# A change to a kernel

A Trainium2 kernel in raw Bass. Each change is traced through the code before it is run; then its result is given, and at the end why.

## The inputs

From the reference program:

~~~python
D_MODEL = 1024
BATCH = 1
SEQ = 256
DEPTH = 2
CHUNK = 64
SB_BLOCK = 128
EPS = 1e-6
GLA_HEADS = 4
GLA_HEAD_K = 64
GLA_HEAD_V = 128
GLA_DK = GLA_HEADS * GLA_HEAD_K
GLA_DV = GLA_HEADS * GLA_HEAD_V
GLA_GATE_RANK = 16
GLA_GATE_NORMALIZER = 16.0
SB_HEADS = 8
SB_HEAD_DIM = 64
SB_D = SB_HEADS * SB_HEAD_DIM
MIX_WIDTH = GLA_DV + SB_D
IN_WIDTH = 2 * GLA_DK + 2 * GLA_DV + GLA_GATE_RANK + 3 * SB_D
CONV_WIDTH = 31
D_FF = -(-8 * D_MODEL // (3 * 256)) * 256
N_EVEN = (DEPTH + 1) // 2
N_ODD = DEPTH // 2
DEPTH_2 = 1
RET_HEADS = 4
RET_QK_DIM = 256
RET_V_DIM = 256
RET_QK = RET_HEADS * RET_QK_DIM
RET_V = RET_HEADS * RET_V_DIM
POOL_WINDOWS = (2, 4, 8, 16)
POOL_GROUPS = 4
POOL_GROUP_DIM = 256
POOL_WIDTH = POOL_GROUPS * POOL_GROUP_DIM
N_BRANCH = 2
IN_WIDTH_2 = 2 * RET_QK + 2 * RET_V + POOL_WIDTH + N_BRANCH * D_MODEL
D_FF_2 = 2816
ROPE_BASE = 10000.0
NORM_EPS = 1e-6
FFN_RES_WEIGHT = 0.5
_drawn_inputs = setup_inputs
def setup_inputs(seed=0):
    out = dict(first_inputs(seed))
    for name, value in second_inputs(seed + 1).items():
        if name != "x":
            out[name + "_2"] = value
    return out
def setup_inputs(seed=0):
    import zlib
    import numpy as np
    out = dict(_drawn_inputs(seed))
    spreads = {}
    factors = {'hy_sb_q_norm': 4.607,
     'hy_sb_k_norm': 5.044,
     'cv_b_pw1': 5.343,
     'cv_ln_b': 5.667,
     'cv_b_pw2': 3.514,
     'norm_ffn1_2': 8.0,
     'norm_mix_2': 5.706,
     'gate_bias_2': 8.0,
     'pool_scale_2': 25.351,
     'norm_ffn2_2': 29.088,
     'norm_final_2': 8.269}
    for name, (base, spread) in spreads.items():
        noise = np.random.default_rng([zlib.crc32(name.encode()), seed]).standard_normal(out[name].shape)
        drawn = base * np.exp(spread * noise) if base else spread * noise
        out[name] = __import__('jax').numpy.asarray(drawn.astype(out[name].dtype))
    for name, factor in factors.items():
        out[name] = (out[name] * factor).astype(out[name].dtype)
    return out
~~~

## The kernel

This version passes the check below. Parts that the changes do not touch are left out, as marked.

~~~python
from contextlib import ExitStack
import concourse.bass as bass
from concourse import mybir
P = 128
D = 1024
T = 256
FC = 11
FAST = 8
UC = 2048
R = 4
S = 4
PIECES = {0: 4, 1: 2, 2: 2}
# ... lines 13 to 25 left out
class Signals:
# ... lines 27 to 36 left out
    def up(self, name, *key, by=1):
        n = self.made[name] = self.made.get(name, 0) + by
        if key:
            assert self.counting or self.value[name, key] == n
            self.value[name, key] = n
        return self.sem(name), by
    def at(self, name, *key):
        name, key = self.same.get((name, key), (name, key))
        if self.counting:
            return self.sem(name), self.value.get((name, key), 1)
        return self.sem(name), self.value[name, key]
    def last(self, name):
        return self.sem(name), self.made[name]
    def alias(self, name, key, other, other_key):
        self.same[name, key] = other, other_key
class Banks:
    def __init__(self, signals):
        self.s, self.of, self.before = signals, {}, {}
# ... lines 55 to 57 left out
    def take(self, b, *key):
        self.of[key], self.before[key] = b, self.uses[b]
        self.uses[b] += 1
        return b
# ... lines 62 to 64 left out
    def room(self, *key):
        return self.s.sem(f"empty{self.of[key]}"), self.before[key]
    def full(self, *key):
        return self.s.up(f"full{self.of[key]}", *key)
    def filled(self, *key):
        return self.s.at(f"full{self.of[key]}", *key)
    def empty(self, *key):
        name = f"empty{self.of[key]}"
        self.s.value[name, key] = self.before[key] + 1
        return self.s.sem(name), 1
# ... lines 75 to 78 left out
        self.engine, self.met = engine, {}
    def wait_ge(self, sem, value):
        if self.met.get(sem.name, 0) < value:
            self.met[sem.name] = value
            self.engine.wait_ge(sem, value)
# ... lines 84 to 88 left out
def build(nc, xin, wst, wg, wg2, cst, par, brow, cosin, rmask, pmat, dft, w_dw, b_dw, out):
    NU = wst.shape[0]
    assert NU == sum(UNITS.values())
    with ExitStack() as ctx:
        def sb(name, shape, dt=F32):
            return ctx.enter_context(nc.sbuf_tensor(name, shape, dt))
        sig = Signals(nc, ctx)
        banks = Banks(sig)
        raw = sb("raw", [P, R, UC])
        whi = sb("whi", [P, S, UC], F32R)
        wlo = sb("wlo", [P, S, UC], F32R)
# ... lines 100 to 109 left out
        AR = sb("AR", [P, 14080])
# ... lines 111 to 113 left out
        ps = [ctx.enter_context(nc.psum_tensor(f"ps{i}", [P, 512], F32)) for i in range(8)]
# ... lines 115 to 118 left out
        rstd, ss = st[:, 0:2], st[:, 2:4]
        junk = AR[:, 13056:14080]
# ... lines 121 to 138 left out
        def tcols(t):
            return slice(P * t, P * t + P)
# ... lines 141 to 149 left out
        def hi(e, q, v):
            if v < NU:
                q.wait_ge(*sig.at("raw%d" % (v % R), v))
                if v >= S:
                    q.wait_ge(*sig.at("used", v - S))
                e.copy(whi[:, v % S, :], raw[:, v % R, :]).then_inc(*sig.up("hi", v))
        def lo(e, q, v):
            if v < NU:
                q.wait_ge(*sig.at("hi", v))
                if v >= S:
                    q.wait_ge(*sig.at("used", v - S))
# ... lines 161 to 165 left out
        def hi_piece(e, q, v, n, k):
            q.wait_ge(*sig.at(f"raw{v}_{k}", v, k))
            s, cols = piece(v, n, k)
            e.copy(whi[:, s, cols], raw[:, s, cols]).then_inc(*sig.up("hi_piece", v, k))
        def lo_piece(e, q, v, n, k):
            s, cols = piece(v, n, k)
# ... lines 172 to 176 left out
        def lo_quarter(e, q, v, k, ready="hi"):
            q.wait_ge(*sig.at(ready, v))
            if v >= S:
                q.wait_ge(*sig.at("used", v - S))
            cols = slice(UC // 4 * k, UC // 4 * k + UC // 4)
            e.scalar_tensor_tensor(out=wlo[:, v % S, cols], in0=raw[:, v % R, cols], scalar=1.0,
                                   in1=whi[:, v % S, cols].bitcast(F32), op0=ALU.mult,
                                   op1=ALU.subtract).then_inc(*sig.up("lo", v) if k == 3 else sig.up("lo_quarter", v, k))
        def hi_half(e, q, v, k):
# ... lines 186 to 188 left out
            if v >= S:
                q.wait_ge(*sig.at("used", v - S))
            cols = slice(UC // 2 * k, UC // 2 * k + UC // 2)
            e.copy(whi[:, v % S, cols], raw[:, v % R, cols]).then_inc(*sig.up("hi", v) if k else sig.up("hi_half", v))
        def mm3(e, o, ah, al, bh, bl, start, stop, skip=False):
            e.matmul(o, ah, bh, start=start, stop=False, skip_group_check=skip)
            e.matmul(o, ah, bl, start=False, stop=False, skip_group_check=skip)
            return e.matmul(o, al, bh, start=False, stop=stop, skip_group_check=skip)
        def mm(e, o, a, b, start=True, stop=True, skip=False):
            return e.matmul(o, a, b, start=start, stop=stop, skip_group_check=skip)
        def tr(e, o, i):
            return e.transpose(o, i, ident[0:i.shape[0], 0:i.shape[0]])
        def h_at(stage, t, half):
            if stage is None:
                return sig.at(f"x{t}{half}", 0)
            if stage == "bp2":
                return sig.at("h_bias", t, half)
            return banks.emptied("acc", stage, t, half)
        def turn_x(e, q, name, after, t, half, src=None, to="x", ready=None):
            b = banks.take_turn(to, name, t, half)
            q.wait_ge(*banks.room(to, name, t, half))
            q.wait_ge(*(ready or h_at(after, t, half)))
# ... lines 211 to 214 left out
            last.then_inc(*banks.full(to, name, t, half))
        def quarter(e, q, key, u, t, j, b, lh, ll, ready):
            if j == 0:
                banks.take(b, key, t)
                q.wait_ge(*banks.room(key, t))
            q.wait_ge(*ready(t, j))
            for k in range(4):
                q.wait_ge(*(sig.at("lo_piece", u + j, k // 2) if u + j in PIECES else lo_at(u + j)))
                kk = 4 * j + k
                s = (u + j) % S
                last = mm3(e, ps[b][:, :], lh[:, kk, tcols(t)], ll[:, kk, tcols(t)], whi[:, s, 512 * k:512 * k + 512],
                           wlo[:, s, 512 * k:512 * k + 512], kk == 0, kk == 7)
            if j == 1:
                last.then_inc(*banks.full(key, t))
                if t == 1:
                    sig.alias("used", (u + 1,), f"full{b}", (key, t))
            elif t == 1:
                last.then_inc(*sig.up("used", u))
        def x_of(name):
            return lambda t, j: banks.emptied("x", name, t, j)
        def chunk(e, q, key, u, ready, bank=(4, 5), lh=xh, ll=xl):
            for t in range(2):
                for j in range(2):
                    quarter(e, q, key, u, t, j, bank[t], lh, ll, ready)
        def out_part(e, q, stage, u, t, k0, lh, ll, acc, first=False, last=False, high=None, low=None):
            q.wait_ge(*(sig.at("hi", u) if low else lo_at(u)))
            if first:
                for half in range(2):
                    banks.take(acc[half], "acc", stage, t, half)
                    q.wait_ge(*banks.room("acc", stage, t, half))
            parts = [(k, half, slice(1024 * k + 512 * half, 1024 * k + 512 * half + 512)) for k in range(2)
                     for half in range(2)]
            if low and first:
                for k, half, c in parts:
                    q.wait_ge(*(high if k else sig.at("first_silu", 0)))
                    mm(e, ps[acc[half]][:, :], lh[:, k0 + k, tcols(t)], whi[:, u % S, c], k == 0, False)
                for k, half, c in parts[0:2]:
                    q.wait_ge(*sig.at("lo_quarter", u, half))
                    mm(e, ps[acc[half]][:, :], lh[:, k0 + k, tcols(t)], wlo[:, u % S, c], False, False)
                q.wait_ge(*low)
                for k, half, c in parts:
                    mm(e, ps[acc[half]][:, :], ll[:, k0 + k, tcols(t)], whi[:, u % S, c], False, False)
                q.wait_ge(*lo_at(u))
                for k, half, c in parts[2:4]:
                    end = mm(e, ps[acc[half]][:, :], lh[:, k0 + k, tcols(t)], wlo[:, u % S, c], False, False)
            elif low:
                q.wait_ge(*high)
                for k, half, c in parts:
                    mm(e, ps[acc[half]][:, :], lh[:, k0 + k, tcols(t)], whi[:, u % S, c], False, False)
                q.wait_ge(*low)
                for k, half, c in parts:
                    mm(e, ps[acc[half]][:, :], ll[:, k0 + k, tcols(t)], whi[:, u % S, c], False, False)
# ... lines 267 to 278 stand in the diff
                    sig.alias("used", (u,), f"full{acc[1]}", ("acc", stage, t, 1))
            elif t == 1:
                end.then_inc(*sig.up("used", u))
        ACC = ((0, 1), (2, 3))
        def xh_at(name, t, half):
            return sig.at("first_high", 0) if (name, t, half) == ("mix0", 0, 0) else sig.at("xh", name, t, half)
        def norm_act(e, q, name, after, t, x_free=None):
            for half in range(2):
                norm_half_act(e, q, name, t, half, x_free)
            norm_square(e, q, name, after, t)
        def norm_half_act(e, q, name, t, half, x_free=None):
            q.wait_ge(*banks.filled("x", name, t, half))
            if x_free:
                q.wait_ge(*x_free)
            b = banks.of["x", name, t, half]
            for i in range(4):
                k = 4 * half + i
                last = e.activation(xh[:, k, tcols(t)], ps[b][:, 128 * i:128 * i + 128], ACT.Copy, bias=0.0,
                                    scale=parm(name, k))
            last.then_inc(*sig.up("xh", name, t, half))
        def norm_square(e, q, name, after, t):
            for half in range(2):
                q.wait_ge(*h_at(after, t, half))
            if "sumsq" in sig.made:
                q.wait_ge(*sig.last("sumsq"))
            e.activation(junk, h[:, t, :], ACT.Square, bias=0.0, scale=1.0,
                         accum_out=ss[:, t:t + 1]).then_inc(*sig.up("sumsq", name, t))
        def norm_half_dve(e, q, name, t, half):
            q.wait_ge(*xh_at(name, t, half))
            b = banks.of["x", name, t, half]
            for i in range(4):
                k = 4 * half + i
                last = e.scalar_tensor_tensor(out=xl[:, k, tcols(t)], in0=ps[b][:, 128 * i:128 * i + 128],
                                              scalar=parm(name, k), in1=xh[:, k, tcols(t)].bitcast(F32), op0=ALU.mult,
                                              op1=ALU.subtract)
            last.then_inc(*banks.empty("x", name, t, half))
        def norm_var(e, q, name, t):
            q.wait_ge(*sig.at("sumsq", name, t))
            e.tensor_scalar(rstd[:, t:t + 1], ss[:, t:t + 1], 1.0 / D, EPS, ALU.mult,
                            ALU.add).then_inc(*sig.up("var", name, t))
# ... lines 319 to 324 left out
        def norm_pool(e, q, name, t):
            q.wait_ge(*sig.at("var", name, t))
            root(e, q, rstd[:, t:t + 1], 1, "rstd", name, t)
        def residual(e, q, stage, before, t, acc, combined=None):
            q.wait_ge(*banks.filled("acc", stage, t, 1))
            for half in range(2):
                cols = slice(512 * half, 512 * half + 512)
                q.wait_ge(*(sig.at("combined", combined, t, half) if combined else h_at(before, t, half)))
                e.tensor_tensor(h[:, t, cols], ps[acc[half]][:, :], h[:, t, cols], ALU.add).then_inc(*banks.empty("acc", stage, t, half))
        def split_turned_act(e, q, to, name, t, half, dh, gain=None, y_free=None):
# ... lines 335 to 338 left out
            if gain is None:
                a = e.activation(dh[:, 4 * half:4 * half + 4, tcols(t)],
                                 ps[b][:, :].rearrange("p (k c) -> p k c", k=4), ACT.Copy, bias=0.0, scale=1.0)
            else:
                for i in range(4):
                    a = e.activation(dh[:, 4 * half + i, tcols(t)], ps[b][:, 128 * i:128 * i + 128], ACT.Copy, bias=0.0,
                                     scale=gain)
            a.then_inc(*sig.up("turned_hi", to, name, t, half))
        def split_turned_dve(e, q, to, name, t, half, dh, dl, gain=None):
            q.wait_ge(*sig.at("turned_hi", to, name, t, half))
            b = banks.of[to, name, t, half]
            if gain is None:
                at = (slice(None), slice(4 * half, 4 * half + 4), tcols(t))
                d = e.tensor_tensor(dl[at], ps[b][:, :].rearrange("p (k c) -> p k c", k=4), dh[at].bitcast(F32),
                                    ALU.subtract)
            else:
                for i in range(4):
                    at = (slice(None), 4 * half + i, tcols(t))
# ... lines 357 to 359 left out
        FF = {"ffn0": ("ff0", 1.0, "hy", "mix1", "mix0"), "ffn1": ("ff1", 1.0, "cv", "n1", "mix1"),
              "n1": ("ffa", 0.5, "ffn1", "nm", "ffn1"), "n2": ("ffb", 0.5, "ret", None, "ret")}
# ... lines 362 to 374 left out
        def tensor_hidden(e, q, f, j):
            b = banks.take(7 if 0 < j <= FAST else 6, "hid", f, j)
            q.wait_ge(*banks.room("hid", f, j))
# ... lines 378 to 381 left out
            last.then_inc(*banks.full("hid", f, j))
        def tensor_fast(e, q, f, u, j, products):
            s = u % S
            b11, t1, b21, b22 = (slice(512 * k, 512 * k + 512) for k in range(4))
            for p in products:
# ... lines 387 to 389 left out
                if j == 0:
                    banks.take(b, "fast", f, p)
                    q.wait_ge(*banks.room("fast", f, p))
# ... lines 393 to 400 left out
                if j == FAST - 1:
                    last.then_inc(*banks.full("fast", f, p))
                elif p == 6:
                    last.then_inc(*sig.up("used", u))
# ... lines 405 to 451 left out
        def scalar_gate_ffn(e, q, f, j, t):
            key = f"{f}_in{j}"
            q.wait_ge(*banks.filled(key, t))
            q.wait_ge(*sig.at("rstd", f, t))
            if j:
                q.wait_ge(*sig.at("hid", f, j - 1, t))
            e.activation(sil[:, t, :], ps[banks.of[key, t]][:, 0:256], ACT.Silu, bias=0.0,
                         scale=rstd[:, t:t + 1]).then_inc(*sig.up("sil", f, j, t))
        def scalar_hidden(e, q, f, j):
            q.wait_ge(*banks.filled("hid", f, j))
            q.wait_ge(*sig.at("used", ff_down(U[FF[f][0]], FAST - 2 if j < FAST + 2 else FAST - 1)))
            k0 = 2 * (j % 4)
            e.activation(yh[:, k0:k0 + 2, :], halves(banks.of["hid", f, j]), ACT.Copy, bias=0.0,
                         scale=1.0).then_inc(*sig.up("yh", f, j))
        def scalar_turned(e, q, f, j):
# ... lines 467 to 476 left out
            if j >= 2:
                q.wait_ge(*sig.at("used", ff_down(U[FF[f][0]], j - 2)))
# ... lines 479 to 484 left out
        def scalar_mixed(e, q, f, j):
            v = ff_down(U[FF[f][0]], j)
            q.wait_ge(*sig.at("mixed", v, 3))
            q.wait_ge(*(sig.at("used", ff_down(U[FF[f][0]], j - 1)) if j else sig.at("y_free", FF[f][4])))
            e.copy(mixh, mix).then_inc(*sig.up("mixed_hi", v))
        def scalar_ffn(e, q, f):
# ... lines 491 to 518 left out
            e.activation(fastw[0], ps[FAST_BANK[0]][:, :], ACT.Copy, bias=0.0, scale=1.0).then_inc(*banks.empty("fast", f, 0))
# ... lines 520 to 543 left out
        def vector_gate_ffn(e, q, f, j, t):
# ... lines 545 to 547 left out
            q.wait_ge(*sig.at("rstd", f, t))
            if weight != 1.0:
                scale = st[:, 92 + t:93 + t]
                if j == 0:
                    e.tensor_scalar(scale, rstd[:, t:t + 1], weight, None, ALU.mult).then_inc(*sig.up("scale", f, t))
# ... lines 553 to 560 left out
        def vector_hidden(e, q, f, j):
            k0 = 2 * (j % 4)
# ... lines 563 to 599 left out
        def vector_combine(e, q, f, steps):
            before = FF[f][2]
            c0, c1 = fastw
            def product(p):
                return ps[FAST_BANK[p]][:, :]
            def part(t, half):
                q.wait_ge(*h_at(before, t, half))
                q.wait_ge(*banks.filled("x", f, t, half))
                q.wait_ge(*sig.at("sumsq", f, t))
                return h[:, t, 512 * half:512 * half + 512]
            for step in steps:
                if step == 0:
                    q.wait_ge(*banks.filled("fast", f, 1))
                    o = part(0, 0)
                    e.tensor_tensor(o, product(1), o, ALU.add).then_inc(*banks.empty("fast", f, 1))
                if step == 1:
# ... lines 616 to 618 left out
                    e.tensor_tensor(o, o, c0, ALU.add).then_inc(*sig.up("combined", f, 0, 0))
                    q.wait_ge(*sig.at("combined", f, 0, 0))
                    q.wait_ge(*banks.filled("fast", f, 5))
                    e.tensor_tensor(c0, product(5), c0, ALU.add).then_inc(*banks.empty("fast", f, 5))
                    q.wait_ge(*banks.emptied("fast", f, 5))
                    q.wait_ge(*banks.filled("fast", f, 6))
                    e.tensor_tensor(c1, product(6), c0, ALU.add).then_inc(*banks.empty("fast", f, 6))
                if step == 2:
                    q.wait_ge(*banks.emptied("fast", f, 6))
                    q.wait_ge(*banks.filled("fast", f, 4))
                    e.tensor_tensor(c0, product(4), c0, ALU.add).then_inc(*sig.up("v"))
                    o = part(1, 0)
                    e.tensor_tensor(o, o, c1, ALU.add).then_inc(*sig.up("v"))
                    o = part(1, 1)
                    e.tensor_tensor(o, o, c1, ALU.add).then_inc(*sig.up("v"))
                    q.wait_ge(*sig.last("v"))
                    o = part(0, 1)
                    e.tensor_tensor(o, o, c0, ALU.add).then_inc(*sig.up("v"))
# ... lines 637 to 641 left out
                    e.tensor_tensor(o, product(4), o, ALU.add).then_inc(*banks.empty("fast", f, 4))
# ... lines 643 to 646 left out
                    e.tensor_tensor(o, product(2), o, ALU.add).then_inc(*banks.empty("fast", f, 2))
# ... lines 648 to 716 left out
        def gpsimd_ffn(e, q, f):
# ... lines 718 to 720 left out
            for j in range(FAST):
# ... lines 722 to 725 left out
                e.tensor_tensor(s1, a21, a22, ALU.add).then_inc(*sig.up("sum1", f, j))
# ... lines 727 to 757 left out
        def tensor_heads(e, q, name, t):
            b = banks.take_turn("turned", name, t)
            q.wait_ge(*banks.room("turned", name, t))
# ... lines 761 to 763 left out
            last.then_inc(*banks.full("turned", name, t))
        def scalar_heads(e, q, name, t):
            q.wait_ge(*banks.filled(name, t))
            q.wait_ge(*sig.at("rstd", "mix0", t))
            if name == "sk":
                q.wait_ge(*sig.at("heads", "sq", t))
            e.activation(sqn[:, t, :], ps[banks.of[name, t]][:, :], ACT.Copy, bias=0.0,
                         scale=rstd[:, t:t + 1]).then_inc(*banks.empty(name, t))
        def vector_heads(e, q, name, t):
# ... lines 773 to 777 left out
            e.tensor_reduce(s8, tp.rearrange("p (h d) -> p h d", h=8), AXX, ALU.add).then_inc(*sig.up("v"))
            q.wait_ge(*sig.last("v"))
            e.tensor_scalar(s8, s8, 1.0 / 64, EPS, ALU.mult, ALU.add).then_inc(*sig.up("heads_var", name, t))
# ... lines 781 to 796 left out
        def scalar_plain(e, q, name, t):
            q.wait_ge(*banks.filled(name, t))
            e.activation(PLAIN[name][:, t, :], ps[4 + t][:, :], ACT.Copy, bias=0.0,
                         scale=rstd[:, t:t + 1]).then_inc(*banks.empty(name, t))
        def tensor_gate_rank(e, q):
            b = banks.take_turn("glT")
            q.wait_ge(*banks.room("glT"))
# ... lines 804 to 814 left out
            last.then_inc(*banks.full("glT"))
        def scalar_gate_rank(e, q):
            q.wait_ge(*banks.filled("glT"))
            q.wait_ge(*sig.last("sumsq"))
            e.activation(glT, ps[banks.of["glT",]][:, 0:256], ACT.Copy, bias=0.0, scale=1.0).then_inc(*banks.empty("glT"))
        def tensor_gate_log(e, q):
            b = banks.take_turn("gate_log")
            q.wait_ge(*banks.room("gate_log"))
# ... lines 823 to 826 left out
            last.then_inc(*banks.full("gate_log"))
        def vector_gate_log(e, q):
# ... lines 829 to 831 left out
            for t in range(2):
                q.wait_ge(*sig.at("rstd", "mix0", t))
# ... lines 834 to 836 left out
        def scalar_gate_log(e, q):
# ... lines 838 to 840 left out
            e.activation(e1, la2, ACT.Abs, bias=0.0, scale=1.0).then_inc(*sig.up("a"))
            q.wait_ge(*sig.last("a"))
            e.activation(e1, e1, ACT.Exp, bias=0.0, scale=-1.0).then_inc(*sig.up("a"))
            q.wait_ge(*sig.last("a"))
            e.activation(e1, e1, ACT.Ln, bias=1.0, scale=1.0).then_inc(*sig.up("gate_ln", 0))
# ... lines 846 to 849 left out
        def tensor_decays(e, q):
            b = banks.take_turn("rest")
            q.wait_ge(*banks.room("rest"))
# ... lines 853 to 855 left out
            last.then_inc(*banks.full("rest"))
            b = banks.take_turn("decay")
            q.wait_ge(*banks.room("decay"))
# ... lines 859 to 862 left out
            last.then_inc(*banks.full("decay"))
        def scalar_decays(e, q):
            q.wait_ge(*banks.filled("rest"))
            q.wait_ge(*sig.at("log_a", 0))
            e.activation(e1, ps[banks.of["rest",]][:, :], ACT.Exp, bias=0.0, scale=1.0 / 16).then_inc(*banks.empty("rest"))
# ... lines 868 to 872 left out
        def tensor_z_scores(e, q, pair):
            heads = (2 * pair, 2 * pair + 1)
            for i in heads:
                banks.take(i % 2, "z", i)
                q.wait_ge(*banks.room("z", i))
# ... lines 878 to 880 left out
            for s0, t0 in ((0, 0), (128, 128)):
                for i in heads:
                    rows = slice(64 * (i % 2), 64 * (i % 2) + 64)
                    last = mm(e, ps[i % 2][:, t0 + s0:t0 + s0 + 256 - t0], skT[rows, pair, s0:s0 + 128], sqT[rows, pair, t0:256])
                    if s0:
                        last.then_inc(*banks.full("z", i))
        def scalar_z_scores(e, q, i):
# ... lines 888 to 893 left out
            e.activation(w, ps[i % 2][:, 0:384], ACT.Abs, bias=0.0, scale=1.0).then_inc(*sig.up("a"))
            q.wait_ge(*sig.last("a"))
            e.activation(w, w, ACT.Exp, bias=0.0, scale=-1.0).then_inc(*sig.up("a"))
            q.wait_ge(*sig.last("a"))
            e.activation(w, w, ACT.Ln, bias=1.0, scale=1.0).then_inc(*sig.up("z_ln", i))
# ... lines 899 to 921 left out
        def tensor_z_between(e, q, i):
            bt = ps[i % 2]
            banks.take(i % 2, "between", i)
            q.wait_ge(*banks.room("between", i))
# ... lines 926 to 931 left out
            last.then_inc(*banks.full("between", i))
        def vector_z_between(e, q, i):
            ls, kp, w = zbufs[i % 2]
            q.wait_ge(*banks.filled("between", i))
            e.tensor_tensor(w, ls, ps[i % 2][:, 0:384], ALU.add).then_inc(*banks.empty("between", i))
        def scalar_z_between(e, q, i):
            w = zbufs[i % 2][2]
            q.wait_ge(*banks.emptied("between", i))
            e.activation(w, w, ACT.Exp, bias=0.0, scale=1.0).then_inc(*sig.up("z_exp", i))
# ... lines 941 to 944 left out
        def tensor_z_values(e, q, pair):
            heads = (2 * pair, 2 * pair + 1)
            bk, c0 = 2 + pair // 2, 256 * (pair % 2)
            if pair % 2 == 0:
                banks.take(bk, "sb", pair // 2)
                q.wait_ge(*banks.room("sb", pair // 2))
# ... lines 951 to 959 left out
            last.then_inc(*(banks.full("sb", pair // 2) if pair % 2 else sig.up("z_read", pair)))
# ... lines 961 to 969 left out
        def tensor_turn_q(e, q):
            b = banks.take_turn("gqT")
            q.wait_ge(*banks.room("gqT"))
# ... lines 973 to 978 left out
            last.then_inc(*banks.full("gqT"))
# ... lines 980 to 989 left out
        def tensor_state(e, q, t):
            bank = [banks.take_turn("update", 2 * t + c) for c in range(2)]
            for c in range(2):
                q.wait_ge(*banks.room("update", 2 * t + c))
# ... lines 994 to 1106 left out
            tensor_low(e, q, 1, 0, (2, 3)).then_inc(*sig.up("used", 0))
# ... lines 1108 to 1486 left out
        def freq_at(c, m):
            if c == 0:
                b, c0, group = (6, 7, 3)[m], 0, m
            else:
                b, c0, group = (None, (6, 7), (4, 5))[c][m // 2], 256 * (m % 2), m // 2
            return b, c0, group
        def tensor_forward(e, q, c):
            at, n = CH[c]
            for t in range(2):
                for j in range(at // 256, (at + n) // 256):
                    q.wait_ge(*sig.at("u_lo", j, t))
                for m in range(3):
                    b, c0, group = freq_at(c, m)
                    first = m == 0 or freq_at(c, m - 1)[2] != group
# ... lines 1501 to 1509 left out
        def tensor_last_forward(e, q, t, ms):
# ... lines 1511 to 1513 left out
            for m in ms:
                b, c0, group = freq_at(2, m)
                first = m == 0 or freq_at(2, m - 1)[2] != group
# ... lines 1517 to 1524 left out
            for m in ms:
                b, c0, group = freq_at(2, m)
# ... lines 1527 to 1584 left out
        def scalar_freq(e, q, c, parts=(0, 1, 2)):
# ... lines 1586 to 1596 left out
        def vector_freq(e, q, c, parts=(0, 1, 2)):
# ... lines 1598 to 1613 left out
        def vector_stats(e, q, t, part):
            c = max(0, part - 1)
            b, c0 = conv_bank(t, c), 256 if part == 1 else 0
            q.wait_ge(*banks.filled("conv", t, c))
            e.bn_stats(bn[:, t, 6 * part:6 * part + 6], ps[b][:, c0:c0 + 256]).then_inc(*sig.up("bn", t, part))
        def vector_moments(e, q, t):
            for part in range(4):
                q.wait_ge(*sig.at("bn", t, part))
            e.bn_aggr(mv[:, 2 * t:2 * t + 2], bn[:, t, :]).then_inc(*sig.up("v"))
            q.wait_ge(*sig.last("v"))
            e.tensor_scalar(mv[:, 2 * t + 1:2 * t + 2], mv[:, 2 * t + 1:2 * t + 2], EPS, None,
                            ALU.add).then_inc(*sig.up("ln_var", t))
# ... lines 1626 to 1634 left out
        def scalar_normed(e, q, t, c):
# ... lines 1636 to 1638 left out
            for part in range(4):
                q.wait_ge(*sig.at("bn", t, part))
            e.activation(xn[:, t, at:at + n], ps[conv_bank(t, c)][:, 0:n], ACT.Identity, bias=st[:, 88 + t:89 + t],
                         scale=mv[:, 2 * t + 1:2 * t + 2]).then_inc(*banks.empty("conv", t, c))
        def tensor_normed(e, q, t, half):
            b = (4, 6)[t] + half
            banks.take(b, "normed", t, half)
            q.wait_ge(*banks.room("normed", t, half))
# ... lines 1647 to 1651 left out
            last.then_inc(*banks.full("normed", t, half))
        def scalar_silu(e, q, t, c):
# ... lines 1654 to 1657 left out
            if (t, c) == (0, 1):
                for g in range(2):
                    q.wait_ge(*banks.filled("freq", 2, g))
                for k in (0, 1):
                    d = e.activation(yh[:, k, tcols(0)], ps[b][:, P * k:P * k + P], ACT.Silu, scale=parm("ln_g", k),
                                     bias=parm("ln_b", k))
                    d.then_inc(*(sig.up("act_hi", 0, 1) if k else sig.up("first_silu", 0)))
                for k in (0, 1):
                    d = e.activation(act[:, k, tcols(0)], ps[b][:, P * k:P * k + P], ACT.Silu, scale=parm("ln_g", k),
                                     bias=parm("ln_b", k))
# ... lines 1668 to 1687 left out
        def tensor_conv(e, q):
            x = x_of("mix1")
            for j in range(4):
                u = U["pw1"] + 2 * j
                for t in range(2):
                    banks.take(4 + t, "pw1", j, t)
                    for i in range(2):
                        if i == 0:
                            q.wait_ge(*banks.room("pw1", j, t))
# ... lines 1697 to 1703 left out
                        if i == 1:
                            last.then_inc(*banks.full("pw1", j, t))
                        elif t == 1:
                            last.then_inc(*sig.up("used", u))
# ... lines 1708 to 1852 left out
        def gpsimd_conv(e, q):
            norm_pool(e, q, "mix1", 1)
            q.wait_ge(*sig.at("ld_bp2", 0))
            for t in range(2):
                for half in range(2):
                    cols = slice(512 * half, 512 * half + 512)
                    q.wait_ge(*h_at("ffn0", t, half))
                    q.wait_ge(*banks.emptied("x", "mix1", t, half))
                    q.wait_ge(*sig.at("sumsq", "mix1", t))
                    e.tensor_tensor(h[:, t, cols], h[:, t, cols], bp2[:, cols], ALU.add).then_inc(*sig.up("h_bias", t, half))
# ... lines 1863 to 1884 left out
        def tensor_pooled(e, q, g):
            b = banks.take_turn("pooled", g)
            q.wait_ge(*banks.room("pooled", g))
# ... lines 1888 to 1890 left out
            for c in (2 * g, 2 * g + 1):
                o = 256 * (c % 2)
                cols = slice(P * c, P * c + P)
                mm(e, ps[b][:, o:o + 256], vn[:, 0, cols], pm[:, g, 0:256], start=c % 2 == 0, stop=False, skip=True)
                last = mm(e, ps[b][:, o + 128:o + 256], vn[:, 1, cols], pm[:, g, 256:384], start=False, stop=True, skip=True)
            last.then_inc(*banks.full("pooled", g))
# ... lines 1897 to 1905 left out
        def scalar_copied(e, q, key, j, t):
            q.wait_ge(*banks.filled(key, t))
            q.wait_ge(*sig.at("rstd", "nm", t))
            if key in ("v0", "v1"):
                q.wait_ge(*banks.filled("pooled", 3))
            e.activation(vn[:, t, 512 * j:512 * j + 512], ps[banks.of[key, t]][:, :], ACT.Copy, bias=0.0,
                         scale=rstd[:, t:t + 1]).then_inc(*banks.empty(key, t))
        def vector_gate(e, q, which, j, t):
# ... lines 1914 to 1916 left out
            q.wait_ge(*sig.at("rstd", "nm", t))
# ... lines 1918 to 1920 left out
            e.scalar_tensor_tensor(out=dst[:, t, 512 * j:512 * j + 512], in0=ps[4 + t][:, :], scalar=rstd[:, t:t + 1],
                                   in1=gb[:, 1024 * which + 512 * j:1024 * which + 512 * j + 512], op0=ALU.mult,
                                   op1=ALU.add).then_inc(*banks.empty(key, t))
        def scalar_gate(e, q, which, j, t):
            g = (merged if which else sig0)[:, t, 512 * j:512 * j + 512]
            q.wait_ge(*banks.emptied(f"g{which}{j}", t))
            e.activation(g, g, ACT.Sigmoid, bias=0.0, scale=1.0).then_inc(*sig.up("gate_sig", which, j, t))
# ... lines 1928 to 1932 left out
        def vector_merge(e, q, j, t):
# ... lines 1934 to 1939 left out
            e.tensor_tensor(m, m, s, ALU.add).then_inc(*sig.up("merged", j, t))
# ... lines 1941 to 1955 left out
        def vector_rotary(e, q, key, before, t):
# ... lines 1957 to 1964 left out
            q.wait_ge(*sig.at("rstd", "nm", t))
# ... lines 1966 to 1978 left out
            e.tensor_tensor(o[:, :, 1, :], o[:, :, 1, :], w, ALU.add).then_inc(*sig.up("rotated", key, t))
        def tensor_rotary_turn(e, q, key, t):
            b = banks.take_turn("rot", key, t)
            q.wait_ge(*banks.room("rot", key, t))
# ... lines 1983 to 1985 left out
            last.then_inc(*banks.full("rot", key, t))
# ... lines 1987 to 1993 left out
        def tensor_ret_scores(e, q, i):
            hh, b = 2 * (i % 2), i % 2
            banks.take(b, "sc", i)
            q.wait_ge(*banks.room("sc", i))
# ... lines 1998 to 2004 left out
            last.then_inc(*banks.full("sc", i))
# ... lines 2006 to 2013 left out
        def tensor_ret_values(e, q, i):
            vc = slice(256 * i, 256 * i + 256)
            s, c0 = sc[i % 2], 256 * (i % 2)
            if i % 2 == 0:
                for t in range(2):
                    banks.take(2 + t, "pv", t, i // 2)
                    q.wait_ge(*banks.room("pv", t, i // 2))
# ... lines 2021 to 2024 left out
            mm(e, ps[3][:, c0:c0 + 256], s[:, 256:384], vn[:, 1, vc], start=False,
               stop=True).then_inc(*(banks.full("pv", 1, i // 2) if i % 2 else sig.up("pv", i)))
# ... lines 2027 to 2033 left out
        def vector_ret_norm(e, q, j):
            for t in range(2):
# ... lines 2036 to 2042 left out
                e.tensor_reduce(s2, r.rearrange("p (h d) -> p h d", h=2), AXX, ALU.add).then_inc(*sig.up("v"))
                q.wait_ge(*sig.last("v"))
                e.tensor_scalar(s2, s2, 1.0 / 256, EPS, ALU.mult, ALU.add).then_inc(*sig.up("ret_var", j, t))
# ... lines 2046 to 2051 left out
        def scalar_ret_gate(e, q, j, t):
# ... lines 2053 to 2056 left out
            e.activation(gt, ps[4 + t][:, :], ACT.Silu, bias=0.0, scale=rstd[:, t:t + 1]).then_inc(*banks.empty(f"gr{j}", t))
# ... lines 2058 to 2062 left out
        def tensor_ret(e, q):
# ... lines 2064 to 2086 left out
            for g in range(4):
                banks.take(g, "pw", g)
                q.wait_ge(*banks.room("pw", g))
# ... lines 2090 to 2095 left out
                last.then_inc(*banks.full("pw", g))
# ... lines 2097 to 2109 left out
            tensor_rotary_turn(e, q, "k0", 0)
            quarter(e, q, "q1", RU["q1"], 0, 0, 4, xh, xl, x)
            quarter(e, q, "q1", RU["q1"], 0, 1, 4, xh, xl, x)
            tensor_rotary_turn(e, q, "k0", 1)
# ... lines 2114 to 2246 left out
        def vector_ret(e, q):
# ... lines 2248 to 2273 left out
            for key, before in (("q0", None), ("k0", "q0")):
# ... lines 2275 to 2277 left out
            vector_rotary(e, q, "q1", "k0", 0)
# ... lines 2279 to 2281 left out
            vector_rotary(e, q, "q1", "k0", 1)
# ... lines 2283 to 2312 left out
            vector_merge(e, q, 1, 0)
            split_turned_dve(e, q, "x", "merge", 0, 0, xh, xl)
            lo(e, q, RU["ru1"] + 4)
            split_turned_dve(e, q, "x", "merge", 1, 0, xh, xl)
            vector_merge(e, q, 1, 1)
            lo(e, q, RU["ru1"] + 5)
            for t in range(2):
                split_turned_dve(e, q, "x", "merge", t, 1, xh, xl)
            lo(e, q, RU["out"] + 4)
            lo(e, q, RU["out"] + 5)
            residual(e, q, "ret", "n1", 0, RACC[0])
            norm_dve(e, q, "n2", 0)
            residual(e, q, "ret", "n1", 1, RACC[1])
            lo(e, q, RU["out"] + 6)
        def gpsimd_ret(e, q):
            norm_pool(e, q, "nm", 1)
            gpsimd_ret_norm(e, q, 0)
# ... lines 2330 to 2336 stand in the diff
            norm_square(e, q, "out", "n2", 0)
# ... lines 2338 to 2375 stand in the diff
            def load_x(t, half):
                load(h[:, t, 512 * half:512 * half + 512], xin[t][half], f"x{t}{half}")
            def load_piece(v, n, k):
                s, cols = piece(v, n, k)
                src = wst[v][P // n * k:P // n * k + P // n, :].rearrange("a (b c) -> (a b) c", b=n)
                e.dma_start(raw[:, v, cols], src).then_inc(*sig.up(f"raw{v}_{k}", v, k, by=16))
            load_x(0, 0)
            load(pr[:, :], par, "ld_par")
            load_piece(0, 4, 0)
            load_piece(0, 4, 1)
            load_x(1, 0)
            load_piece(0, 4, 2)
            load_piece(0, 4, 3)
            load_x(0, 1)
            load_x(1, 1)
            load_piece(1, 2, 0)
            load_piece(1, 2, 1)
# ... lines 2393 to 2399 left out
            for v in range(R, NU):
# ... lines 2401 to 2406 left out
                if v == U["ff0"] + 31:
                    q.wait_ge(*sig.at("used", ff_down(U["ff0"], FAST - 1)))
                    load(bp1, brow["b_pw1"], "ld_bp1")
                if v == U["pw1"] + 2:
                    for t in range(2):
                        for half in range(2):
                            q.wait_ge(*sig.at("combined", "ffn0", t, half))
                    load(bp2, brow["b_pw2"], "ld_bp2")
                if v == R0 + 4:
                    q.wait_ge(*sig.at("used", ff_down(U["ffa"], FAST - 1)))
                    load(gb, brow["gate_bias"], "ld_gb")
                    load(cosn.rearrange("p a b c -> p (a b c)"), cosin, "ld_cs")
                    load(rm.rearrange("p a b -> p (a b)"), rmask, "ld_rm")
                    load(pm.rearrange("p a b -> p (a b)"), pmat, "ld_pm")
                q.wait_ge(*lo_at(v - R))
                load(raw[:, v % R, :], wst[v], "raw%d" % (v % R), v)
            q.wait_ge(*sig.at("used", ff_down(U["ffb"], FAST - 1)))
# ... lines 2424 to 2433 stand in the diff
            tensor_conv(e, q)
            tensor_ffn(e, q, "ffn1")
            tensor_ffn(e, q, "n1")
            tensor_ret(e, q)
            tensor_ffn(e, q, "n2")
        def scalar_program(e, q):
            scalar_hybrid(e, q)
            scalar_ffn(e, q, "ffn0")
            scalar_conv(e, q)
            scalar_ffn(e, q, "ffn1")
            scalar_ffn(e, q, "n1")
            scalar_ret(e, q)
            scalar_ffn(e, q, "n2")
            scalar_out(e, q)
        def vector_program(e, q):
            vector_hybrid(e, q)
            vector_ffn(e, q, "ffn0")
# ... lines 2451 to 2454 left out
            vector_ffn(e, q, "n2")
            vector_out(e, q)
        def gpsimd_program(e, q):
# ... lines 2458 to 2463 left out
            gpsimd_ffn(e, q, "n2")
# ... lines 2465 to 2496 left out
    half = 128
# ... lines 2498 to 2545 left out
def layout(i):
# ... lines 2547 to 2583 left out
    def cols(x):
# ... lines 2585 to 2624 left out
~~~

## The check

Each version is built for the chip and then run in the instruction-level simulator with its race detector on. The run must end, and the outputs must be finite and agree with the reference within bounds. A version can fail by a data race, a semaphore race, a deadlock, NaN or inf, wrong values, a read of memory that it has not written, or a refusal by the build. The simulator fills memory that was never written with NaN and refuses most reads of bytes that still belong to an earlier tile.

## Change 1, to the kernel above

~~~diff
--- before.py
+++ after.py
@@ -267,12 +267,22 @@
                 q.wait_ge(*lo_at(u))
                 for k, half, c in parts:
                     end = mm(e, ps[acc[half]][:, :], lh[:, k0 + k, tcols(t)], wlo[:, u % S, c], False, False)
+            elif last and stage == "n2" and t == 1:
+                for at, n in ((0, 512), (512, 256), (768, 256)):
+                    b, c0 = ps[acc[at // 512]], at % 512
+                    for k in range(2):
+                        c = slice(1024 * k + at, 1024 * k + at + n)
+                        end = mm3(e, b[:, c0:c0 + n], lh[:, k0 + k, tcols(t)], ll[:, k0 + k, tcols(t)],
+                                  whi[:, u % S, c], wlo[:, u % S, c], False, k == 1, skip=True)
+                    if at == 0:
+                        end.then_inc(*banks.full("acc", stage, t, 0))
+                    elif at == 512:
+                        end.then_inc(*sig.up("third_quarter", 0))
             else:
-                for k, half, c in (sorted(parts, key=lambda x: x[1]) if last and stage == "n2" and t == 1 else parts):
+                for k, half, c in parts:
                     end = mm3(e, ps[acc[half]][:, :], lh[:, k0 + k, tcols(t)], ll[:, k0 + k, tcols(t)],
-                              whi[:, u % S, c], wlo[:, u % S, c], first and k == 0, last and k == 1)
-                    if (last and stage == "n2") and t == 1 and k == 1 and half == 0:
-                        end.then_inc(*banks.full("acc", stage, t, 0))
+                              whi[:, u % S, c], wlo[:, u % S, c], first and k == 0, last and k == 1,
+                              skip=stage == "n2" and t == 1)
             if last:
                 end.then_inc(*banks.full("acc", stage, t, 1))
                 if t == 1:
@@ -2330,7 +2340,6 @@
             gpsimd_ret_norm(e, q, 1)
             norm_pool(e, q, "n2", 0)
         ms = st[:, 84:86]
-        LEFT = 640
         fin = ar(0, 1024)
         res = ar(1024, 2, D)
         def scalar_out(e, q):
@@ -2338,38 +2347,48 @@
             q.wait_ge(*sig.at("rstd", "out", 0))
             q.wait_ge(*sig.at("gained_first", 0))
             e.activation(res[:, 0, :], res[:, 0, :], ACT.Copy, bias=0.0, scale=rstd[:, 0:1]).then_inc(*sig.up("out", 0))
-            for half in range(2):
-                q.wait_ge(*h_at("n2", 1, half))
-                q.wait_ge(*(sig.at("sumsq", "out", 0) if half == 0 else sig.at("mean_half", 0)))
-                e.activation(junk[:, 512 * half:512 * half + 512], h[:, 1, 512 * half:512 * half + 512], ACT.Square, bias=0.0,
-                             scale=1.0 / 32, accum_out=ms[:, half:half + 1]).then_inc(*sig.up("mean_half", half))
+            q.wait_ge(*sig.at("sumsq", "out", 0))
+            q.wait_ge(*h_at("n2", 1, 0))
+            q.wait_ge(*sig.at("third_added", 0))
+            e.activation(junk[:, 0:768], h[:, 1, 0:768], ACT.Square, bias=0.0,
+                         scale=1.0 / 32, accum_out=ms[:, 0:1]).then_inc(*sig.up("mean_part", 0))
+            q.wait_ge(*h_at("n2", 1, 1))
+            e.activation(junk[:, 768:1024], h[:, 1, 768:1024], ACT.Square, bias=0.0,
+                         scale=1.0 / 32, accum_out=ms[:, 1:2]).then_inc(*sig.up("mean_part", 1))
             q.wait_ge(*sig.at("rstd", "out", 1))
             q.wait_ge(*sig.at("gained", 1, 1))
-            e.activation(res[:, 1, LEFT:D], res[:, 1, LEFT:D], ACT.Copy, bias=0.0,
-                         scale=rstd[:, 1:2]).then_inc(*sig.up("out_right", 1))
-            q.wait_ge(*sig.at("out_right", 1))
-            e.dma_start(out[1][:, LEFT:D], res[:, 1, LEFT:D]).then_inc(*sig.up("stored_right", 1, by=16))
+            e.activation(res[:, 1, 0:512], res[:, 1, 0:512], ACT.Copy, bias=0.0,
+                         scale=rstd[:, 1:2]).then_inc(*sig.up("out_left", 1))
+            q.wait_ge(*sig.at("out_left", 1))
+            e.dma_start(out[1][:, 0:512], res[:, 1, 0:512]).then_inc(*sig.up("stored_left", 1, by=16))
         def vector_out(e, q):
             q.wait_ge(*sig.at("ld_fin", 0))
             for half in range(2):
                 q.wait_ge(*h_at("n2", 0, half))
             e.tensor_tensor(res[:, 0, :], h[:, 0, :], fin, ALU.mult).then_inc(*sig.up("gained_first", 0))
             norm_var(e, q, "out", 0)
-            for half in range(2):
-                cols = slice(512 * half, 512 * half + 512)
-                q.wait_ge(*banks.filled("acc", "n2", 1, half))
-                q.wait_ge(*sig.at("combined", "n2", 1, half))
-                e.tensor_tensor(h[:, 1, cols], ps[ACC[1][half]][:, :], h[:, 1, cols],
-                                ALU.add).then_inc(*banks.empty("acc", "n2", 1, half))
-                q.wait_ge(*h_at("n2", 1, half))
-                e.tensor_tensor(res[:, 1, cols], h[:, 1, cols], fin[:, cols], ALU.mult).then_inc(*sig.up("gained", 1, half))
-            for half in range(2):
-                q.wait_ge(*sig.at("mean_half", half))
+            q.wait_ge(*banks.filled("acc", "n2", 1, 0))
+            q.wait_ge(*sig.at("combined", "n2", 1, 0))
+            e.tensor_tensor(h[:, 1, 0:512], ps[ACC[1][0]][:, :], h[:, 1, 0:512], ALU.add).then_inc(*banks.empty("acc", "n2", 1, 0))
+            q.wait_ge(*sig.at("third_quarter", 0))
+            q.wait_ge(*sig.at("combined", "n2", 1, 1))
+            e.tensor_tensor(h[:, 1, 512:768], ps[ACC[1][1]][:, 0:256], h[:, 1, 512:768],
+                            ALU.add).then_inc(*sig.up("third_added", 0))
+            q.wait_ge(*h_at("n2", 1, 0))
+            e.tensor_tensor(res[:, 1, 0:256], h[:, 1, 0:256], fin[:, 0:256], ALU.mult).then_inc(*sig.up("gained", 1, 0))
+            q.wait_ge(*banks.filled("acc", "n2", 1, 1))
+            e.tensor_tensor(h[:, 1, 768:1024], ps[ACC[1][1]][:, 256:512], h[:, 1, 768:1024],
+                            ALU.add).then_inc(*banks.empty("acc", "n2", 1, 1))
+            e.tensor_tensor(res[:, 1, 256:512], h[:, 1, 256:512], fin[:, 256:512], ALU.mult).then_inc(*sig.up("gained", 1, 1))
+            for part in range(2):
+                q.wait_ge(*sig.at("mean_part", part))
             q.wait_ge(*sig.at("rstd", "n2", 1))
             e.tensor_scalar(rstd[:, 1:2], ms[:, 0:1], ms[:, 1:2], EPS, ALU.add, ALU.add).then_inc(*sig.up("var", "out", 1))
             q.wait_ge(*sig.at("rstd", "out", 1))
-            q.wait_ge(*sig.at("gained", 1, 1))
-            e.tensor_scalar(res[:, 1, 0:LEFT], res[:, 1, 0:LEFT], rstd[:, 1:2], None, ALU.mult).then_inc(*sig.up("out_left", 1))
+            q.wait_ge(*sig.at("third_added", 0))
+            q.wait_ge(*h_at("n2", 1, 1))
+            e.scalar_tensor_tensor(out=res[:, 1, 512:1024], in0=h[:, 1, 512:1024], scalar=rstd[:, 1:2], in1=fin[:, 512:1024],
+                                   op0=ALU.mult, op1=ALU.mult).then_inc(*sig.up("out_right", 1))
         def sync_program(e, q):
             def load(dst, src, name, key=0):
                 e.dma_start(dst, src).then_inc(*sig.up(name, key, by=16))
@@ -2424,10 +2443,10 @@
             load(fin, brow["norm_final"], "ld_fin")
             q.wait_ge(*sig.at("out", 0))
             e.dma_start(out[0], res[:, 0, :]).then_inc(*sig.up("stored", 0, by=16))
-            q.wait_ge(*sig.at("out_left", 1))
-            e.dma_start(out[1][:, 0:LEFT], res[:, 1, 0:LEFT]).then_inc(*sig.up("stored", 1, by=16))
+            q.wait_ge(*sig.at("out_right", 1))
+            e.dma_start(out[1][:, 512:D], res[:, 1, 512:D]).then_inc(*sig.up("stored", 1, by=16))
             q.wait_ge(*sig.at("stored", 1))
-            q.wait_ge(*sig.at("stored_right", 1))
+            q.wait_ge(*sig.at("stored_left", 1))
         def tensor_program(e, q):
             tensor_hybrid(e, q)
             tensor_ffn(e, q, "ffn0")
~~~

### Trace

1. The diff, hunk by hunk.
- Hunk 1, `out_part`: a new branch for `last and stage == "n2" and t == 1` writes banks `acc[0]`, `acc[1]` in three column pieces, with a new signal `third_quarter`. The `else` branch gains `skip=stage == "n2" and t == 1`.
- Hunk 2: `LEFT` is removed.
- Hunk 3, `scalar_out`: the two Squares cover 0:768 and 768:1024 of `h[:, 1]` and `junk`, with signal `mean_part`. ScalarE now scales and stores `res[:, 1, 0:512]` (`out_left`, `stored_left`).
- Hunk 3, `vector_out`: the residual add is split into 0:512, 512:768 and 768:1024, with signal `third_added`. `gained` covers 0:256 and 256:512. One `scalar_tensor_tensor` writes `res[:, 1, 512:1024]` (`out_right`).
- Hunk 4, `sync_program`: stores `out[1][:, 512:D]` and waits on `stored_left`.

2. The new TensorE loop by hand. `vector_out` reads `ps[ACC[1][half]]`, so `acc` is (2, 3) for t = 1.
- at = 0, n = 512: bank 2, c0 = 0. Weight columns 0:512 for k = 0 and 1024:1536 for k = 1. Six matmuls, the last increments `full2`.
- at = 512, n = 256: bank 3, columns 0:256. Weight columns 512:768 and 1536:1792. The last matmul increments `third_quarter` to 1.
- at = 768, n = 256: bank 3, c0 = 256, columns 256:512. Weight columns 768:1024 and 1792:2048. The last matmul increments `full3` through `if last: end.then_inc(*banks.full("acc", stage, t, 1))`.
The weight slices together equal the old `parts` slices, and 2048 is `UC`, so they stay in bounds.

3. Do the pieces accumulate correctly? Every new matmul has `start=False`. An earlier `out_part` of the group opens both banks over all 512 columns with `first and k == 0`, which sets the written-bits, so the pieces add to the partial sums. The `stop` flag on a piece leaves the bits as they are, as the Trainium skill, "PSUM — Partial Sum Buffer", states for `last_mm`. The sums are right. The calls of `out_part` for n2 are left out, so the `low` argument of the last call is not printed; the old `else` branch carried the same `last and stage == "n2" and t == 1` case, so that case reaches the new branch.

4. Is the read of bank 2 ordered? `q.wait_ge(*banks.filled("acc", "n2", 1, 0))` waits for the last matmul into bank 2. TensorE writes only bank 3 after that. This closes.

5. Is the first read of bank 3 kept apart from TensorE? VectorE runs `q.wait_ge(*sig.at("third_quarter", 0))`, then `combined`, then
`e.tensor_tensor(h[:, 1, 512:768], ps[ACC[1][1]][:, 0:256], h[:, 1, 512:768], ALU.add)`.
`third_quarter` fires when columns 0:256 are complete, so the bytes read are final. TensorE has no wait between the at = 512 piece and the at = 768 piece: the loop goes straight on to six matmuls into `ps[3][:, 256:512]`, on the 128 token partitions of `tcols(1)`. The VectorE read also covers all 128 partitions of bank 3.

6. Does any printed wait order these two? The VectorE read waits on `third_quarter` and on `combined` ("n2", 1, 1). The latter comes from earlier VectorE work and says nothing about the at = 768 matmuls. The wait `banks.filled("acc", "n2", 1, 1)` comes two instructions after the read. TensorE never waits on `third_added`; only `scalar_out` and `vector_out` do. So the read of columns 0:256 and the six writes of columns 256:512 are unordered, in one bank and in all four quadrants. The Trainium skill, "PSUM — Partial Sum Buffer", states that two engines on one bank and quadrant collide even at disjoint columns, that the hardware raises an error instead of arbitrating, and that guarding must go by bank and quadrant and not by address. `skip=True` maps to `skip_group_check` on the matmul and adds no wait. The old code read bank 3 only after `filled(..., 1)`. This is a new PSUM bank conflict, and the missing order is the same on every schedule.

7. The second read of bank 3, columns 256:512, follows `q.wait_ge(*banks.filled("acc", "n2", 1, 1))`, after the last matmul. `combined` ("n2", 1, 1) has already been waited on in this queue. That access is ordered.

8. Same-engine dependencies on VectorE. `res[:, 1, 0:256]` reads `h[:, 1, 0:256]` after `h_at("n2", 1, 0)`, the increment of the 0:512 add; the same wait covers the read of `h[:, 1, 256:512]`. The final `scalar_tensor_tensor` reads `h[:, 1, 512:1024]` after `third_added` and `h_at("n2", 1, 1)`, and `rstd[:, 1:2]` after `rstd` ("out", 1). `fin` is loaded under `ld_fin`, waited on at the top. Its operands are all SBUF on the same partitions with a `[P, 1]` scalar, which VectorE accepts.

9. ScalarE Squares. The first reads `h[:, 1, 0:768]` after `h_at("n2", 1, 0)` and `third_added`, and overwrites `junk` after `sumsq` ("out", 0). The second reads 768:1024 after `h_at("n2", 1, 1)`, now incremented by the 768:1024 add. The `junk` ranges are disjoint and `ms[:, 0:1]`, `ms[:, 1:2]` are separate words. One wait went with the old block: the second Square no longer waits for the first (`mean_half` 0). No printed address is shared between them; the engine accumulator is common, and the Trainium skill does not say whether back-to-back accumulator outputs on ScalarE need a wait. This stays a lesser, open point. The value is the sum of (x/32)² over 1024 columns, the mean square, as before.

10. ScalarE scaling of `res[:, 1, 0:512]` waits on `gained` (1, 1), value 2. Both `gained` increments come from VectorE instructions, one per quarter, so value 2 requires both. It also waits on `rstd` ("out", 1). VectorE writes the disjoint 512:1024 range.

11. Stores. ScalarE stores 0:512 after `out_left`; SyncE stores 512:1024 after `out_right`. `stored` (1) is value 32, met only when both DMAs on that semaphore land, and `stored_left` is 16. The output columns are all covered once.

12. Is there a cycle? ScalarE needs `third_added` and `empty3` from VectorE, both issued before VectorE waits on `mean_part`. VectorE needs `third_quarter` and `full3`, which TensorE posts without waiting on either engine at that point. `var` ("out", 1) is raised before VectorE waits on `rstd` ("out", 1), and ScalarE issues both Squares, which raise `mean_part`, before its own wait on `rstd` ("out", 1). No cycle forms. New semaphores are `third_quarter` and `third_added`, while `mean_part` and `stored_left` replace `mean_half` and `stored_right`; the total count cannot be formed from the printed lines.

13. Weighing. Indices, sums, SBUF waits and stores hold. The fault met first is in steps 5 and 6: VectorE reads `ps[3][:, 0:256]` while TensorE may still be writing `ps[3][:, 256:512]`, with no semaphore between them. The accumulator point of step 9 comes later and is unproven. The forecast is a failure by a PSUM bank conflict on bank 3.

Verdict before the run: it fails with a data race (chance of passing: 10 in 100).

### Result

The version failed with a data race.

~~~text
PsumBankConflict: PSUM bank conflict (core 0): DVE READ(ps3) and the earlier PE WRITE(ps3) both use PSUM bank 3, partitions 0-31, and nothing orders them: the earlier instruction is PE instruction #5445 and engine DVE is only synchronized with PE instructions through #5439.
Prior Instruction I-6694 :  PE Matmult out=[dt.float32@ps3_set+256:[[512, 128], [1, 256]]] in=[dt.float32r@whi_set+1792:[[8192, 128], [1, 256]], dt.float32r@yl_set+1408:[[2048, 128], [1, 128]]] start_tensor_calc=False stop_tensor_calc=True tile_size=(128, 128) tile_position=(0, 0)  update:S[full3]++1
Current Instruction I-10893 : DVE TensorTensor wait:S[empty4]>=34 out=[dt.float32@h_set+1536:[[2048, 128], [1, 256]]] in=[dt.float32@ps3_set:[[512, 128], [1, 256]], dt.float32@h_set+1536:[[2048, 128], [1, 256]]] op=AluOpType.add  update:S[third_added]++1
~~~

## Trying a fix

Steps 5 and 6 found this fault. PE instruction #5445, updating `full3`, ends the at = 768 piece; #5439, six matmuls earlier, ends the at = 512 piece and raises `third_quarter`. The DVE read updating `third_added` must wait for `full3`, since both pieces share bank 3; a TensorE wait would stall matmuls instead.

~~~diff
--- before.py
+++ after.py
@@ -277,6 +277,4 @@
                     if at == 0:
                         end.then_inc(*banks.full("acc", stage, t, 0))
-                    elif at == 512:
-                        end.then_inc(*sig.up("third_quarter", 0))
             else:
                 for k, half, c in parts:
@@ -2371,5 +2369,5 @@
             q.wait_ge(*sig.at("combined", "n2", 1, 0))
             e.tensor_tensor(h[:, 1, 0:512], ps[ACC[1][0]][:, :], h[:, 1, 0:512], ALU.add).then_inc(*banks.empty("acc", "n2", 1, 0))
-            q.wait_ge(*sig.at("third_quarter", 0))
+            q.wait_ge(*banks.filled("acc", "n2", 1, 1))
             q.wait_ge(*sig.at("combined", "n2", 1, 1))
             e.tensor_tensor(h[:, 1, 512:768], ps[ACC[1][1]][:, 0:256], h[:, 1, 512:768],
~~~

Every VectorE read of bank 3 now follows the `full3` increment of the last matmul, so neither the 512:768 add nor the 768:1024 add can meet a TensorE write. TensorE gains no wait, so no cycle appears, and one semaphore fewer is used. The later `filled` wait becomes redundant. The remaining risk is a fault further on that this one hid, such as around the two Squares or the new output split; their printed waits look complete. Chance of passing: 90 in 100.

The patched version passed the check.

The pass confirms that the wait on `full3` removes the reported conflict; the patched version was not run on a chip. The patch cures the fault. It gives up the overlap: the 512:768 add and `third_added` now come after the last matmul, while the split of adds, Squares and stores stays. "Every VectorE read of bank 3" in the forecast is too wide: the patch orders the two reads in `vector_out`.

## Why change 1 failed

The deciding rule comes from the Trainium skill, "PSUM — Partial Sum Buffer": TensorE and VectorE must be kept apart by bank and quadrant, even at disjoint columns. In `vector_out` the kernel before the change read bank 3 only after `banks.filled("acc", "n2", 1, half)`, which for half 1 covered the last write to the whole bank. By the same page a chip would be harmed when the accesses overlap: a collision error and wrong read data (not run).

The trace in hindsight. The forecast was right, and steps 5 and 6 decided it. Step 3 rested on left-out calls of `out_part`; the reported write of 256 columns of `ps3` at offset 256 shows that the new branch was reached. Step 12 rested partly on left-out lines for `rstd` ("out", 1): the call that raises it is not printed; the patched version ran to the end. The doubt of step 9, two Squares with `accum_out` and no wait of the second on the first, concerns lines that the patched version keeps. It passed the check with them, which does not settle the effect on a chip (not run).

To carry over. When a change splits a matmul output into column pieces to let VectorE or ScalarE start early, check that every TensorE write to that bank and quadrant, at whatever columns, is ordered against the read: either the reader waits for the write, or TensorE waits for the reader before it issues the write. A piece that is to be written while the other is read needs a different bank or different quadrants.
